# A change to a kernel

A Trainium2 kernel in Tile. Each change is traced through the code before it is run; then its result is given, and at the end why.

## The inputs

From the reference program:

~~~python
D_MODEL = 1024
BATCH = 1
SEQ = 512
DEPTH = 2
GRID_W = 64
CTX_LEN = 256
ALPHA = (2 * DEPTH) ** 0.25
BETA = (8 * DEPTH) ** -0.25
LN_EPS = 1e-6
D_FF = ((math.ceil(8 * D_MODEL / 3) + 255) // 256) * 256
RWKV_HEAD = 64
D_A = 3 * D_MODEL // 4
H_A = D_A // RWKV_HEAD
DECAY_LORA = 64
ICL_LORA = 64
GATE_LORA = 128
GN_EPS = 64e-5
D_B = D_MODEL - D_A
POOL_WINDOWS = (2, 4, 8, 16)
POOL_GROUP = D_B // len(POOL_WINDOWS)
C_RW = 3 * D_A + 2 * DECAY_LORA + 2 * ICL_LORA + GATE_LORA
D_IN_EVEN = C_RW + D_B
NA_HEAD = 64
H_C = D_MODEL // NA_HEAD
NA_KH = 8
NA_KW = 16
N_EVEN = (DEPTH + 1) // 2
N_ODD = DEPTH // 2
kernel_name = 'rwkv7_pool_natten_hybrid_dit'
_drawn_inputs = setup_inputs
def setup_inputs(seed: int = 0) -> dict:
    key = jax.random.key(seed)
    ks = jax.random.split(key, 32)
    D = D_MODEL
    f32 = jnp.float32
    def n(k, shape, s):
        return jax.random.normal(k, shape, f32) * s
    return {
        'x': n(ks[0], (BATCH, SEQ, D), 1.0),
        'c': n(ks[1], (BATCH, D), 1.0),
        'ctx': n(ks[2], (BATCH, CTX_LEN, D), 1.0),
        'c_ctx': n(ks[3], (D,), 1.0),
        'ada_w': n(ks[4], (DEPTH, D, 6 * D), 0.5 * D ** -0.5),
        'ada_b': n(ks[5], (DEPTH, 6 * D), 0.02),
        'ln_g': 1.0 + n(ks[6], (DEPTH, 2, D), 0.05),
        'ln_b': n(ks[7], (DEPTH, 2, D), 0.02),
        'ffn_w1': n(ks[8], (DEPTH, D, D_FF), D ** -0.5),
        'ffn_w3': n(ks[9], (DEPTH, D, D_FF), D ** -0.5),
        'ffn_w2': n(ks[10], (DEPTH, D_FF, D), BETA * D_FF ** -0.5),
        'ev_w_in': n(ks[11], (N_EVEN, D, D_IN_EVEN), D ** -0.5),
        'ev_shift_mu': jax.random.uniform(ks[12], (N_EVEN, 2, C_RW), f32, 0.0, 0.5),
        'ev_w0': jax.random.uniform(ks[13], (N_EVEN, 2, D_A), f32, -6.5, -1.5),
        'ev_w2': n(ks[14], (N_EVEN, 2, DECAY_LORA, D_A), 0.5 * DECAY_LORA ** -0.5),
        'ev_a0': n(ks[15], (N_EVEN, 2, D_A), 0.1),
        'ev_a2': n(ks[16], (N_EVEN, 2, ICL_LORA, D_A), 0.5 * ICL_LORA ** -0.5),
        'ev_g2': n(ks[17], (N_EVEN, GATE_LORA, D_A), GATE_LORA ** -0.5),
        'ev_k_k': 0.85 + n(ks[18], (N_EVEN, D_A), 0.05),
        'ev_k_a': 1.0 + n(ks[19], (N_EVEN, D_A), 0.05),
        'ev_r_k': n(ks[20], (N_EVEN, H_A, RWKV_HEAD), 0.1),
        'ev_lnx_g': 1.0 + n(ks[21], (N_EVEN, D_A), 0.05),
        'ev_lnx_b': n(ks[22], (N_EVEN, D_A), 0.02),
        'ev_pool_w': n(ks[23], (N_EVEN, len(POOL_WINDOWS), POOL_GROUP, POOL_GROUP), POOL_GROUP ** -0.5),
        'ev_pool_scale': 1.0 + n(ks[24], (N_EVEN, D_B), 0.1),
        'ev_w_out': n(ks[25], (N_EVEN, D, D), BETA * D ** -0.5),
        'od_w_in': n(ks[26], (N_ODD, D, 3 * D), D ** -0.5),
        'od_rpb': n(ks[27], (N_ODD, H_C, 2 * NA_KH - 1, 2 * NA_KW - 1), 0.05),
        'od_w_out': n(ks[28], (N_ODD, D, D), BETA * D ** -0.5),
    }
def setup_inputs(seed=0):
    import zlib
    import numpy as np
    out = dict(_drawn_inputs(seed))
    spreads = {}
    factors = {'ctx': 3.487,
     'ada_b': 5.532,
     'ev_w2': 8.0,
     'ev_a0': 8.0,
     'ev_a2': 7.004,
     'ev_k_k': 22.896,
     'ev_k_a': 8.0,
     'ev_r_k': 3.707,
     'ev_lnx_g': 28.449,
     'ev_lnx_b': 64.0,
     'ev_pool_scale': 8.0,
     'od_rpb': 64.0}
    for name, (base, spread) in spreads.items():
        noise = np.random.default_rng([zlib.crc32(name.encode()), seed]).standard_normal(out[name].shape)
        drawn = base * np.exp(spread * noise) if base else spread * noise
        out[name] = __import__('jax').numpy.asarray(drawn.astype(out[name].dtype))
    for name, factor in factors.items():
        out[name] = (out[name] * factor).astype(out[name].dtype)
    return out
~~~

## The kernel

This version passes the check below. Parts that the changes do not touch are left out, as marked.

~~~python
from contextlib import ExitStack, contextmanager, nullcontext
from itertools import islice
from types import SimpleNamespace
import numpy as np
import concourse.bass as bass
import concourse.tile as tile
from concourse import mybir
F32 = mybir.dt.float32
F32R = mybir.dt.float32r
AF = mybir.ActivationFunctionType
ALU = mybir.AluOpType
AX = mybir.AxisListType
PSUM = bass.MemoryType.PSUM
P = 128
NX_, NT_, NS_, NAR_, NA1_, NR_, NY_ = 2, 5, 4, 1, 4, 3, 4
ND_, NK_, NBK_, NGO_, NAW_ = 6, 3, 2, 3, 3
ADA0 = 12
POOL_LO = 1
SETS = 9 * "0123"
STAGES = (
    "cl", "c0", "c1 C0", "c2 C1", "cp", "c3 C2 p9", "c4 C3 p9", "m4", "c5 C4 p9", "free", "m4", "C5 p9 ll", "s14 p18 a20 l0", "s14 p27 a32 l1 L0 l2", "s14 q27 a20 L1 l3 L2", "l4 L3 l5 L4 lp", "gend", "L5", "end",
)
CBG, CAHEAD, CEV, LBG, LAHEAD, LEV_ = 1, 8, 1, 0, 0, 9
CWR_, CWL_ = 3, 3
LATL, KEYL = 9, 0
REST = 1
POOL_S = 0
LEV = dict(c=1, C=2, p=0, s=0, q=1, m=4, a=5, l=5, L=5, X=2)
MIX = (0, 1, 2, 3, 6, 7, 4, 5)
D = 1024
KD = 8
TL, TC = 512, 256
T = TL + TC
NC = T // 64
FF = 22
NP = 6
ALPHA = 4.0 ** 0.25
LN_EPS = 1e-6
GN_EPS = 64e-5
DEC = float(np.exp(-0.5)) * 0.5
V_MU0, V_MU1, V_W0, V_A0, V_KK, V_KA, V_RK, V_LG, V_LB, V_PS, V_AB, V_C = 0, 21, 42, 54, 66, 72, 78, 84, 90, 96, 98, 194
V_NG, V_NB = 210, 242
V_N = 274
C_ID, C_BO, C_BO2, C_SEL, C_KS, C_A12, C_AI, C_MU, C_N = 0, 128, 256, 258, 260, 516, 644, 708, 712
def pieces():
    return ((0, TC, 1), (TC, TL, 0))
def strided(t, dims, offset=0):
    return bass.AP(t.tensor, t.offset + offset, [t.ap[0], *dims])
def chained(*gens):
    for g in gens:
        yield from g
class Kernel:
    def __init__(self, ctx, tc, a, out):
        self.ctx, self.tc, self.nc, self.a, self.out = ctx, tc, tc.nc, a, out
        self.now = 0
        self.ps = {}
        self.const = ctx.enter_context(tc.tile_pool(name="const", bufs=1))
        self.wp = ctx.enter_context(tc.tile_pool(name="wp", bufs=2))
    @contextmanager
    def level(self, level):
        tc, old = self.tc, self.now
        tc.cur_priority += (level - old) * 1000000
        self.now = level
        yield
        tc.cur_priority -= (level - old) * 1000000
        self.now = old
    def bank(self, tag, shape=None):
        t = self.ps[tag].tile([P, 512], F32, name=tag, tag=tag, bufs=self.banks[tag])
        if shape is None:
            return t
        n = int(np.prod(shape))
        names = "abcd"[: len(shape)]
        return t[:, :n].rearrange(
            "p (%s) -> p %s" % (" ".join(names), " ".join(names)), **dict(zip(names, shape))
        )
    def split(self, raw, shape, tag="w", bufs=2, pool=None):
        pool = pool or self.split_pool
        hi = pool.tile(shape, F32R, name=tag + "hi", tag=tag + "hi", bufs=bufs)
        lo = pool.tile(shape, F32R, name=tag + "lo", tag=tag + "lo", bufs=bufs)
        self.nc.scalar.copy(out=hi, in_=raw)
        (self.nc.gpsimd if POOL_LO else self.nc.vector).tensor_tensor(out=lo, in0=raw, in1=hi, op=ALU.subtract)
        return hi, lo
    def weight(self, src, shape):
        raw = self.wp.tile(shape, F32, name="wraw", tag="wraw", bufs=3)
        self.nc.sync.dma_start(out=raw, in_=src)
        return self.split(raw, shape, bufs=2)
    def mm3(self, ps, l, r, first, last, after=None):
        (lh, ll), (rh, rl) = l, r
        mm = self.nc.tensor.matmul
        with self.tc.issue_after(after.ins) if after else nullcontext():
            mm(ps, lhsT=lh, rhs=rh, start=first, stop=False)
        mm(ps, lhsT=lh, rhs=rl, start=False, stop=False)
        self.last = mm(ps, lhsT=ll, rhs=rh, start=False, stop=last)
    def setup(self):
        nc, a = self.nc, self.a
        vec = self.const.tile([P, V_N], F32, name="vec")
        nc.sync.dma_start(out=vec, in_=a.vec)
        cst = self.const.tile([P, C_N], F32, name="cst")
        nc.scalar.dma_start(out=cst, in_=a.cst)
        self.vec, self.cst = vec, cst
        self.ident = cst[:, C_ID:C_ID + 128]
        nh = self.const.tile([P, 16], F32, name="nh")
        nc.vector.memset(nh, -0.5)
        self.nhalf = nh
        self.zero = self.const.tile([P, 256], mybir.dt.bfloat16, name="zero")
        nc.vector.memset(self.zero, 0.0)
        cs = self.const.tile([P, KD, 32], F32, name="cs")
        nc.vector.memset(cs, 0.0)
        cv = vec[:, V_C:V_C + 16].rearrange("p (k i) -> p k i", i=2)
        th = self.const.tile([P, KD, 2], F32, name="th")
# ... lines 111 to 113 left out
        self.cs = cs
        self.modT = self.const.tile([P, 2, 48, 2], F32, name="modT")
# ... lines 116 to 118 left out
        om = self.const.tile([P, 21], F32, name="om")
# ... lines 120 to 122 left out
        hw = self.const.tile([P, 24], F32, name="hw")
        nc.vector.tensor_scalar(out=hw, in0=vec[:, V_W0:V_W0 + 24], scalar1=0.5, scalar2=None, op0=ALU.mult)
        self.hw0, self.ha0 = hw[:, 0:12], hw[:, 12:24]
        hk = self.const.tile([P, 12], F32, name="hk")
# ... lines 127 to 130 left out
    def ada_loads(self, groups, new):
        for layer, g in groups:
            for k in range(KD):
                w = new()
                self.nc.sync.dma_start(out=w, in_=self.a.ada_w[layer, g, :, k, :])
                yield w
# ... lines 137 to 164 left out
    def mod(self, layer, which, k, stream):
        return self.modT[:, layer, which * 8 + k, stream:stream + 1]
    def modulate(self, h, st, pools):
        nc, a = self.nc, self.a
        off, n, _ = pieces()[1 - st]
        nk, parts = KD // len(pools), []
        h[1 - st] = lambda k: tuple(x[:, k % nk, :] for x in parts[k // nk])
        for k in range(KD):
            if k % nk == 0:
                parts.append([pools[k // nk]().tile([P, nk, n], F32R, name=s) for s in ("hhi", "hlo")])
# ... lines 175 to 182 left out
            yield 1
    def project(self, h, src, piece, done):
        off, n, st = piece
        with self.level(self.now - 1):
            w = [self.weight(src[:, 4 * i:4 * i + 4, :], [P, 4, P]) for i in range(2)]
        t = self.bank("g", (n,))
        for k in range(KD):
            wk = tuple(x[:, k % 4, :] for x in w[k // 4])
            self.mm3(t, wk, h[1 - st](k), k == 0, k == KD - 1)
            yield n / T
        with self.level(self.now - 1):
            done(t)
    def shift_mix(self, ft, out):
        nc, v, n = self.nc, self.vec, out.shape[1]
        def done(p):
            nc.scalar.activation(out=out, in_=p, func=AF.Copy, scale=self.om[:, ft:ft + 1])
            for mu, o, i in ((V_MU0, 1, 0), (V_MU1, 0, 1)):
                dst = out[:, o:o + n - 1]
                nc.vector.scalar_tensor_tensor(
                    out=dst, in0=p[:, i:i + n - 1], scalar=v[:, mu + ft:mu + ft + 1], in1=dst, op0=ALU.mult, op1=ALU.add
                )
        return done
    def layer0_mix(self):
# ... lines 206 to 212 left out
        self.pt_d, self.bk_d = groups("pt", [2, P, 4, 65]), groups("bk", [2, P, 2, 4, 64])
# ... lines 214 to 218 left out
        pool = lambda st, name, **kw: st.enter_context(tc.tile_pool(name=name, bufs=1, **kw))
        psum = lambda st, name, tags, side="left": st.enter_context(self.psum(name, tags, side))
        C = [Job(self, p, 0) for p in range(0, NP, 2)]
        L = []
# ... lines 223 to 226 left out
        self.banks = {"g": 2, "k": 1, "w": 2, "c": 1, "S": 1, "y": 1, "s": 1, "v": 2}
        self.right = ExitStack()
        both, first = ExitStack(), ExitStack()
# ... lines 230 to 239 left out
        self.S0 = rp.tile([P, NP, 2, 64], F32, name="S0")
        self.PL = rp.tile([P, NP, NC, 2], F32, name="PL")
        rm = self.rm = fk.tile([P, 4, 65], mybir.dt.bfloat16, name="rm")
        nc.vector.memset(rm, 1.0)
        nc.vector.memset(rm[:, :, 0:1], 0.0)
        with self.level(1):
            z = rp.tile([P, 512], F32, name="z", tag="x", bufs=NX_)
# ... lines 247 to 251 left out
        wslot = lambda: self.wp.tile([P, 512], F32, name="wraw", tag="wraw", bufs=3)
        def new(sets):
            slots = iter(99 * [(n, t) for t in ("lh", "lh", "tok") for n in sets])
            def tile():
                n, t = next(slots)
                return self.sets[n].tile([P, 512], F32, name="aw", tag=t, bufs=4 if t == "lh" else 2)
            return tile
        for _ in self.adas([(0, g) for g in range(4)], lambda: self.bank("g"), new("0123"), 16, wslot):
# ... lines 260 to 263 left out
        for _ in self.modulate(h, 1, [lambda: self.lp[1]]):
# ... lines 265 to 267 left out
        later = chained(*(j.prep() for j in L[:1]))
# ... lines 269 to 317 left out
        for _ in L[NP - 1].readouts():
            pass
        both.close()
    def loras(self, h, piece):
        nc, a = self.nc, self.a
        for i in range(3):
            t = self.lora[piece[2]][i] = self.lp[piece[2]].tile([P, piece[1]], F32, name="lora", tag="lora", bufs=3)
            yield from self.project(h, a.w_in[18 + i], piece, self.shift_mix(18 + i, t))
            if i == 0:
                nc.scalar.activation(out=t, in_=t, func=AF.Tanh)
            if i == 2:
                nc.scalar.activation(out=t, in_=t, func=AF.Tanh, scale=0.5)
                nc.vector.tensor_scalar(out=t, in0=t, scalar1=0.5, scalar2=0.5, op0=ALU.mult, op1=ALU.add)
    def keys(self, p, groups):
        nc, a, V, fp = self.nc, self.a, self.nc.vector, self.fk
        tile = lambda nm, l=64: fp.tile([P, 4, l], F32, name=nm, tag="de", bufs=ND_)
        flat = lambda t: t.rearrange("p c l -> p (c l)")
        tt = lambda o, x, y, op=ALU.mult: V.tensor_tensor(out=o, in0=x, in1=y, op=op)
        lw = fp.tile([P, 3, 128], F32, name="lw", tag="lw", bufs=1)
        nc.sync.dma_start(out=lw, in_=a.lora[p])
        for g in groups:
            low = [by_group(l, g) for l in zip(*self.lora)]
            k, kk, r = (fp.tile([P, 4, 64], F32, name=n, tag="kr", bufs=NK_) for n in ("k", "kk", "r"))
# ... lines 341 to 343 left out
            for d in range(2):
# ... lines 345 to 350 left out
                q, bk = tile("q", 65), fp.tile([P, 2, 4, 64], F32, name="bk", tag="bkd", bufs=NBK_)
# ... lines 352 to 385 left out
    def go(self, name, n=T):
        return self.fp.tile([P, n], F32, name=name, tag="go", bufs=NGO_)
    def gemm(self, h, p, piece):
        nc, a, cst, V = self.nc, self.a, self.cst, self.nc.vector
# ... lines 390 to 392 left out
        def project(ft, name):
            t = self.go(name, n)
            yield from self.project(h, a.w_in[ft], piece, self.shift_mix(ft, t))
            nc.sync.dma_start(out=self.rkv_d[ft][st], in_=t)
            return t
# ... lines 398 to 402 left out
        with self.level(self.now - 1):
# ... lines 404 to 406 left out
            nr = self.rp.tile([P, 2 * nt], F32, name="nr", tag="nr", bufs=2)
# ... lines 408 to 420 left out
    def pools(self, h, piece):
        for g in range(2):
            yield from self.project(h, self.a.w_in[21 + g], piece, self.pool_tile(g, piece))
    def at(self, level, gen):
        while True:
            with self.level(level):
                c = next(gen, None)
            if c is None:
                return
            yield c
    def emit(self, *parts):
        live = [[level, iter(g), n, 0.0] for level, g, n in parts if n]
        while live:
            e = min(live, key=lambda e: e[3] / e[2])
            with self.level(e[0]):
                c = next(e[1], None)
            if c is None:
                live.remove(e)
            else:
                e[3] += c
    @contextmanager
    def psum(self, name, tags, side="left"):
        with self.tc.tile_pool(name=name, bufs=1, space=PSUM, side=side) as ps:
            for t in tags:
                self.ps[t] = ps
            yield
    def pool_tile(self, g, piece):
        nc, a, vec = self.nc, self.a, self.vec
        V = nc.vector
        off, n, _ = piece
        pooled = self.go("pooled", n)
        nc.sync.dma_start(out=pooled, in_=a.inv_count[g][:, off:off + n])
        pw = self.rp.tile([P, 64], F32, name="pw", tag="pw", bufs=1)
        nc.sync.dma_start(out=pw, in_=a.pool_w[g])
        def done(ps):
            W = n + 16
# ... lines 457 to 475 left out
            for h in range(2):
                rows = slice(64 * h, 64 * h + 64)
                nc.tensor.matmul(pp[rows, :], lhsT=pw[rows, :], rhs=pooled[rows, :], start=True, stop=True)
            nc.scalar.activation(out=b[0][:, 0:n], in_=pp, func=AF.Copy, scale=vec[:, V_PS + g:V_PS + g + 1])
            for i in range(n // 256):
                nc.gpsimd.dma_start(out=self.mix_d[6 + g][off // 256 + i], in_=b[0][:, 256 * i:256 * i + 256])
        return done
    def norm_constants(self):
        nc, cp = self.nc, self.const
        self.ones = cp.tile([P, P], F32, name="ones")
        nc.vector.memset(self.ones, 1.0 / D)
        lng, lnb = (self.vec[:, v:v + 32].rearrange("p (w k) -> p w k", k=KD) for v in (V_NG, V_NB))
        self.ab = cp.tile([P, 4, 2, KD], F32, name="ab")
        for i, v in enumerate((lng, lnb)):
            nc.vector.tensor_scalar(out=self.ab[:, :, i], in0=v, scalar1=ALPHA, scalar2=None, op0=ALU.mult)
        self.lng, self.lnb = lng, lnb
        self.AB = cp.tile([P, 3, 2, KD, 2], F32, name="AB")
    def join_norm(self, i):
        V = self.nc.vector
        layer, sh = ((0, 3), (1, 0), (1, 3))[i]
        m = lambda w: self.modT[:, layer, 8 * w:8 * w + 8, :]
        wide = lambda t: t.unsqueeze(2).broadcast_to([P, KD, 2])
        A, B = self.AB[:, i, 0], self.AB[:, i, 1]
        V.tensor_tensor(out=A, in0=m(sh + 1), in1=wide(self.lng[:, i]), op=ALU.mult)
        V.tensor_tensor(out=B, in0=m(sh + 1), in1=wide(self.lnb[:, i]), op=ALU.mult)
        V.tensor_tensor(out=B, in0=B, in1=m(sh), op=ALU.add)
    def context(self, wide, pool):
        f = self.cx = Flow(self, pool, "c", 0, TC, 1, "s", CBG, wide=wide, slots=dict(t=3, ln=4, f=2, wraw=CWR_, whi=3, wlo=CWL_))
        f.load()
        f.mix()
        self.join_norm(0)
        for part in (f.mixer_out(0, self.a.w_out, MIX), f.ffn(0, pool, 5, 6)):
            for _ in part:
                pass
    def context_keys(self, pool, after):
        nc, a, f = self.nc, self.a, self.cx
        self.kc = []
        f.lo = nc.vector
        yield from f.normed(1)
        for m in range(KD):
            kc = tuple(pool.tile([P, TC], F32R, name="kc%s%d" % (s, m)) for s in ("hi", "lo"))
            ps = f.bank()
            yield from f.column(ps, a.wk[m], KD, f.act, after=after)
            nc.scalar.copy(out=kc[0], in_=ps)
            nc.vector.tensor_tensor(out=kc[1], in0=ps, in1=kc[0], op=ALU.subtract)
            self.kc.append(kc)
        self.vc = pool.tile([P, 2, D], F32, name="vc")
        yield from self.value_tiles(f, lambda t, cs: self.vc[:, t, cs], lambda: self.bank("v"))
    def value_tiles(self, f, dst, bank):
        nc, a = self.nc, self.a
        for half in range(2):
            cs = slice(512 * half, 512 * half + 512)
            banks = [bank() for _ in range(f.n // P)]
            for k in range(KD):
                w = f.weight(a.wv[k, :, cs], [P, 512])
                for t, b in enumerate(banks):
                    self.mm3(b, tuple(x[:, k, P * t:P * t + P] for x in f.h), w, k == 0, k == KD - 1)
                    yield 1
            for t, b in enumerate(banks):
                (nc.vector.tensor_copy if t % 2 else nc.scalar.copy)(out=dst(t, cs), in_=b)
    def values(self, ap, f):
        nc = self.nc
        v = ap.tile([P, 4, D], F32, name="v")
        vs = ap.tile([P, 3, D], F32, name="vs")
        yield from self.value_tiles(f, lambda t, cs: v[:, t, cs], lambda: self.next_bank())
        for t in range(3):
            nc.sync.dma_start(out=vs[0:64, t, :], in_=v[64:128, t, :])
            nc.sync.dma_start(out=vs[64:128, t, :], in_=v[0:64, t + 1, :])
        self.v = v, vs
    def next_bank(self):
        self.turn += 1
        return self.bank("yw"[self.turn % 2])
    def queries(self, ap, f, m):
        nc, a = self.nc, self.a
        V = nc.vector
        new = lambda nm, n: [ap.tile([P, n], F32R, name=nm + s, tag=nm + s, bufs=2) for s in ("hi", "lo")]
        q, k = self.qk[m] = new("q", TL), new("k", TL)
        for j, src in enumerate((a.wq, a.wk)):
            ps = self.bank("w", (TL,))
            yield from f.column(ps, src[m], KD, f.act)
            if j:
                nc.scalar.copy(out=k[0], in_=ps)
                V.tensor_tensor(out=k[1], in0=ps, in1=k[0], op=ALU.subtract)
            else:
                nc.scalar.mul(out=q[0], in_=ps, mul=0.125)
                V.scalar_tensor_tensor(out=q[1], in0=ps, scalar=0.125, in1=q[0], op0=ALU.mult, op1=ALU.subtract)
    def attention(self, ap, f, m, o):
        nc, a = self.nc, self.a
        V, mm = nc.vector, nc.tensor.matmul
        v, vs = self.v
        (q, k), kc, vc = self.qk[m], self.kc[m], self.vc
        bm = []
        for j in range(2):
            run = ap.tile([P, 272], F32, name="run", tag="run", bufs=2)
            for hf in range(2):
                off = 16 + (2 * m + j) * 480 + 8 * hf
                src = bass.AP(a.rpb.tensor, a.rpb.offset + off, [[32, 8], [1, 8], [1, 272]])
                nc.sync.dma_start(out=run[64 * hf:64 * hf + 64, :], in_=src)
            b = ap.tile([P, 3, 256], F32, name="bm", tag="bm", bufs=3)
            for ty in range(3):
                nc.gpsimd.tensor_tensor(out=b[:, ty], in0=run[:, 8 * ty:8 * ty + 256], in1=self.mask[:, ty], op=ALU.add)
            bm.append(b)
        po = self.bank("s", (4, P))
        for cb in range(4):
            ty = (0, 1, 1, 2)[cb]
            gs = (0, 1, 3, 4)[cb]
            sT = [None] * 2
            for j in range(2):
                hd = slice(64 * j, 64 * j + 64)
                ps = self.bank("y")
                lq = tuple(x[hd, cb * P:cb * P + P] for x in q)
                self.mm3(ps[:, 0:256], lq, tuple(x[hd, 64 * gs:64 * gs + 256] for x in k), True, True)
                self.mm3(ps[:, 256:512], lq, tuple(x[hd, :] for x in kc), True, True)
                loc = ps[:, 0:256].rearrange("p (g r c) -> p g r c", g=4, r=8)
                V.tensor_tensor(
                    out=loc, in0=loc, in1=bm[j][:, ty, ::-1].rearrange("p (r g c) -> p g r c", g=4, r=8), op=ALU.add
                )
                mx = ap.tile([P, 2], F32, name="mx", tag="mx", bufs=4)
                V.tensor_reduce(out=mx[:, 0:1], in_=ps, axis=AX.X, op=ALU.max, negate=True)
                s = f.tmp("s")
                nc.scalar.activation(out=s, in_=ps, func=AF.Exp, bias=mx[:, 0:1], accum_out=mx[:, 1:2])
                V.reciprocal(out=mx[:, 1:2], in_=mx[:, 1:2])
                nc.gpsimd.tensor_scalar(out=s, in0=s, scalar1=mx[:, 1:2], scalar2=0.0, op0=ALU.mult, op1=ALU.add)
                pt = self.bank("v", (4, P))
                for i in range(4):
                    nc.tensor.transpose(out=pt[:, i, :], in_=s[:, i * P:i * P + P], identity=self.ident)
                sT[j] = f.tmp("sT", "ln").rearrange("p (i t) -> p i t", i=4)
                nc.scalar.copy(out=sT[j], in_=pt)
                yield 1
            for i in range(4):
                for j in range(2):
                    if i < 2:
                        src = v[:, gs // 2 + i] if gs % 2 == 0 else vs[:, gs // 2 + i]
                    else:
                        src = vc[:, i - 2]
                    hc = slice((2 * m + j) * 64, (2 * m + j) * 64 + 64)
                    mm(po[64 * j:64 * j + 64, cb, :], lhsT=src[:, hc], rhs=sT[j][:, i, :], start=i == 0, stop=i == 3)
            if cb % 2:
                cs = slice(P * cb - P, P * cb + P)
                done = po[:, cb - 1:cb + 1].rearrange("p c t -> p (c t)")
                if m < KD - 1:
                    nc.scalar.copy(out=o[:, m, cs], in_=done)
                else:
                    hi, lo = f.act(m)
                    nc.scalar.copy(out=hi[:, cs], in_=done)
                    V.tensor_tensor(out=lo[:, cs], in0=done, in1=hi[:, cs], op=ALU.subtract)
    def mixed(self, f, o):
        for k in range(KD - 1):
            hi, lo = f.act(k)
            self.nc.scalar.copy(out=hi, in_=o[:, k, :])
            self.nc.vector.tensor_tensor(out=lo, in0=o[:, k, :], in1=hi, op=ALU.subtract)
            yield 1
    def latents(self, right):
        nc, a, tc, ctx = self.nc, self.a, self.tc, self.ctx
        self.turn = 0
        pool = lambda st, name, side="left": st.enter_context(tc.tile_pool(name=name, bufs=1, side=side))
        kv = pool(ctx, "kv")
        psl = self.psum("psl", "y")
        self.banks["y"] = 3
        ctx.enter_context(psl)
        f = Flow(self, pool(ctx, "lp"), "l", TC, TL, 0, "ywywy", LBG, dict(t=3, ln=4, f=2, whi=3, wlo=3))
        f.load()
        f.mix()
        run = lambda g: [None for _ in g]
        with self.level(LATL):
            run(f.mixer_out(0, a.w_out, MIX))
        with ExitStack() as st:
            gp = pool(st, "gp")
            new = lambda: gp.tile([P, 512], F32, name="aw", tag="aw", bufs=NAW_)
            md = lambda: gp.tile([P, 512], F32, name="md", tag="aw", bufs=NAW_)
            self.emit((LATL, f.ffn(0, gp, 4, 5), 528), (LATL, self.adas([(1, g) for g in range(12)], lambda: self.bank("v"), new, NAW_ - 1, md), 150))
            last = self.last
            self.join_norm(1)
            self.join_norm(2)
            with self.level(KEYL):
                run(self.context_keys(kv, last))
            run(f.normed(1))
        right.close()
        with ExitStack() as st:
            ap = pool(st, "ap")
            self.mask = ap.tile([P, 3, 256], F32, name="mask")
            nc.scalar.dma_start(out=self.mask, in_=a.mask)
            self.qk = [None] * KD
            o = ap.tile([P, KD, TL], F32, name="o")
            run(self.values(ap, f))
            run(self.queries(ap, f, 0))
            for m in range(KD):
                parts = [(0, self.attention(ap, f, m, o), 8)]
                if m + 1 < KD:
                    parts.append((0, self.queries(ap, f, m + 1), 16))
                else:
                    parts.append((0, self.mixed(f, o), 7))
                self.emit(*parts)
        run(f.mixer_out(2, a.w_out1))
        run(f.ffn(1, pool(ctx, "gp1"), 11, 16))
        run(f.normed(3, True))
    def run(self):
        self.setup()
        self.layer0_mix()
        self.latents(self.right)
class Flow:
    def __init__(self, kern, pool, prefix, off, n, stream, banks, bg, slots, wide=None):
        self.K, self.nc, self.pool, self.prefix = kern, kern.nc, pool, prefix
        self.ahead, self.ev = (CAHEAD, CEV) if stream else (LAHEAD, LEV_)
        self.off, self.n, self.stream, self.banks, self.bg = off, n, stream, banks, bg
        self.slots, self.turn, self.halves = slots, 0, []
        self.lo = kern.nc.gpsimd if stream else kern.nc.vector
        wide = self.wide = wide or pool
        self.xz = wide.tile([P, KD, n], F32, name=prefix + "xz")
        self.h = tuple(wide.tile([P, KD, n], F32R, name=prefix + s) for s in ("hhi", "hlo"))
    def tmp(self, name, tag="t"):
        return self.pool.tile([P, self.n], F32, name=name, tag=self.prefix + tag, bufs=self.slots[tag])
    def bank(self, n=None):
        self.turn += 1
        n = n or self.n
        if len(self.banks) > 1:
            return self.K.bank(self.banks[self.turn % len(self.banks)], (n,))
        if not self.halves:
            self.halves.append(self.K.bank(self.banks, (2, 256)))
        return self.halves[0][:, self.turn % 2, 0:n]
    def load(self):
        nc = self.nc
        for k in range(KD):
            nc.sync.dma_start(out=self.xz[:, k, :], in_=self.K.a.xp[:, k, self.off:self.off + self.n])
            nc.gpsimd.tensor_scalar(
                out=self.xz[:, k, :], in0=self.xz[:, k, :], scalar1=ALPHA, scalar2=0.0, op0=ALU.mult, op1=ALU.add
            )
    def act(self, k):
        return tuple(x[:, k, :] for x in self.h)
    def weight(self, src, shape):
        tile = lambda s, t: self.wide.tile(shape, t, name="w" + s, tag=self.prefix + "w" + s, bufs=self.slots["w" + s])
        with self.K.level(self.ahead):
            return self.fetch(tile, src, shape)
    def fetch(self, tile, src, shape):
        raw = tile("raw", F32) if self.stream else self.K.wp.tile(shape, F32, name="wraw", tag="wraw", bufs=3)
        hi, lo = tile("hi", F32R), tile("lo", F32R)
        self.nc.sync.dma_start(out=raw, in_=src)
        self.nc.scalar.copy(out=hi, in_=raw)
        self.lo.tensor_tensor(out=lo, in0=raw, in1=hi, op=ALU.subtract)
        return hi, lo
    def column(self, ps, src, nk, act, order=None, after=None):
        w, order = {}, order or range(nk)
        for k in order:
            i = k // 4
            if i not in w:
                w[i] = self.weight(src[:, 4 * i:min(4 * i + 4, nk), :], [P, min(4, nk - 4 * i), P])
            self.K.mm3(ps, tuple(x[:, k % 4, :] for x in w[i]), act(k), k == order[0], k == order[-1], after)
            yield 1
    def gated(self, layer, which, m, ps):
        z = self.xz[:, m, :]
        self.nc.vector.scalar_tensor_tensor(
            out=z, in0=ps, scalar=self.K.mod(layer, which, m, self.stream), in1=z, op0=ALU.mult, op1=ALU.add
        )
    def sums(self, m):
        K, nc = self.K, self.nc
        V, G = nc.vector, nc.gpsimd
        tt = lambda o, x, y, op, e=V: e.tensor_tensor(out=o, in0=x, in1=y, op=op)
        z = [self.xz[:, k, :] for k in range(KD)]
        if m == 0:
            pm = self.bank()
            nc.tensor.matmul(pm, lhsT=K.ones, rhs=z[0], start=True, stop=True)
            s = self.tmp("s", "ln")
            nc.scalar.mul(out=s, in_=pm, mul=float(KD))
            for k in range(KD):
                tt(z[k], z[k], s, ALU.subtract, G if k else V)
        sq = self.tmp("sq") if m else self.tmp("s2", "ln")
        nc.scalar.activation(out=sq, in_=z[m], func=AF.Square)
        if m == 0:
            self.s1, self.s2 = self.tmp("s1", "ln"), sq
        elif m == 1:
            tt(self.s1, z[0], z[1], ALU.add)
# ... lines 747 to 750 left out
    def normed(self, i, last=False):
        K, nc, n = self.K, self.nc, self.n
        V, G = nc.vector, nc.gpsimd
        tt = lambda o, x, y, op, e=V: e.tensor_tensor(out=o, in0=x, in1=y, op=op)
        z = [self.xz[:, k, :] for k in range(KD)]
        nt = n // P
        p2 = self.bank(2 * nt)
        mu, sv = self.tmp("mu", "ln"), self.pool.tile([P, 2, nt], F32, name="sv", tag=self.prefix + "sv", bufs=1)
        for t in range(nt):
            for j, x in enumerate((self.s1, self.s2)):
                nc.tensor.matmul(
                    p2[:, 2 * t + j:2 * t + j + 1], lhsT=x[:, t * P:t * P + P], rhs=K.ones[:, 0:1], start=True, stop=True
                )
        V.tensor_copy(sv.rearrange("p j t -> p t j"), p2.rearrange("p (t j) -> p t j", j=2))
        p1 = self.bank()
        nc.tensor.matmul(p1, lhsT=K.ones, rhs=self.s1, start=True, stop=True)
        mean, rs = sv[:, 0], sv[:, 1]
        tt(mean, mean, mean, ALU.mult)
        V.scalar_tensor_tensor(out=rs, in0=rs, scalar=LN_EPS, in1=mean, op0=ALU.add, op1=ALU.subtract)
        tt(rs, rs, K.nhalf[:, 0:nt], ALU.pow, G)
        nc.scalar.copy(out=mu, in_=p1)
        pr = self.bank()
        for t in range(nt):
            nc.tensor.matmul(
                pr[:, t * P:t * P + P], lhsT=rs[:, t:t + 1].broadcast_to([P, P]), rhs=K.ident, start=True, stop=True
            )
        rs = self.tmp("rs", "ln")
        nc.scalar.copy(out=rs, in_=pr)
        yield 1
        for k in range(KD):
            nk = self.tmp("n")
            tt(nk, z[k], mu, ALU.subtract, G if k % 2 else V)
            tt(nk, nk, rs, ALU.mult)
            raw = self.tmp("raw")
            if last:
                nc.scalar.activation(
                    out=raw, in_=nk, func=AF.Identity, scale=K.lng[:, i, k:k + 1], bias=K.lnb[:, i, k:k + 1]
                )
                nc.sync.dma_start(out=K.out[:, k, :], in_=raw)
                continue
            st = self.stream
            nc.scalar.activation(
                out=raw, in_=nk, func=AF.Identity, scale=K.AB[:, i, 0, k, st:st + 1], bias=K.AB[:, i, 1, k, st:st + 1]
            )
            if not (st and i):
                G.tensor_scalar(
                    out=z[k], in0=nk, scalar1=K.ab[:, i, 0, k:k + 1], scalar2=K.ab[:, i, 1, k:k + 1], op0=ALU.mult, op1=ALU.add
                )
            hi, lo = self.act(k)
            nc.scalar.copy(out=hi, in_=raw)
            tt(lo, raw, hi, ALU.subtract)
            yield 1
    def mixer_out(self, i, src, order=None):
        layer = i // 2
        for m in range(KD):
            ps = self.bank()
            yield from self.column(ps, src[m], KD, self.act, order)
            with self.K.level(self.ev):
                self.gated(layer, 2, m, ps)
            with self.K.level(self.bg):
                self.sums(m)
        with self.K.level(self.bg):
            yield from self.normed(i)
# ... lines 814 to 826 left out
    def ffn(self, layer, gp, per, bufs):
        K, nc, n, a = self.K, self.nc, self.n, self.K.a
        for f0 in range(0, FF, per):
            fs = range(f0, min(f0 + per, FF))
            g = {}
            for f in fs:
                pl = [self.bank() for _ in range(2)]
                for ps, src in zip(pl, (a.w1, a.w3)):
                    yield from self.column(ps, src[layer, f], KD, self.act)
                g[f] = gp.tile([P, 2, n], F32R, name="g", tag=self.prefix + "g", bufs=bufs)
                with K.level(self.ev):
                    sl = self.tmp("sl", "f")
                    nc.scalar.activation(out=sl, in_=pl[0], func=AF.Silu)
                    nc.vector.tensor_tensor(out=sl, in0=sl, in1=pl[1], op=ALU.mult)
                    nc.scalar.copy(out=g[f][:, 0], in_=sl)
                    nc.vector.tensor_tensor(out=g[f][:, 1], in0=sl, in1=g[f][:, 0], op=ALU.subtract)
            for m in range(KD):
                ps = self.bank()
                yield from self.column(ps, a.w2[layer, m][:, fs[0]:fs[-1] + 1, :], len(fs), lambda k: (g[f0 + k][:, 0], g[f0 + k][:, 1]))
                with K.level(self.ev):
                    self.gated(layer, 5, m, ps)
                if fs[-1] == FF - 1:
                    with K.level(self.bg):
                        self.sums(m)
class Job:
    def __init__(self, kern, pair, sg, after=None):
        self.K, self.nc, self.pair, self.sg, self.after = kern, kern.nc, pair, sg, after
        self.hd = [slice(0, 64), slice(64, 128)]
        self.v = "v" if sg else "w"
    def m(self, l, nm, shape, n=1):
        return self.sets[l].tile([P, *shape], F32, name=nm, tag=nm, bufs=n)
    def x(self, nm, shape):
        return self.K.rp.tile([P, *shape], F32, name=nm, tag="x", bufs=NX_)
    def t(self, nm, shape):
        return self.K.rp.tile([P, *shape], F32, name=nm, tag="t", bufs=NT_)
    def s(self, nm, shape=(4, 64)):
        return self.K.rp.tile([P, *shape], F32, name=nm, tag="s", bufs=NS_)
    def prep(self):
        self.sets = []
        yield from self.head()
        yield from self.inverse()
    def head(self):
        K, nc, hd = self.K, self.nc, self.hd
        V = nc.vector
        self.turn = K.jobs % 2
        K.jobs += 1
        self.AR = K.rp.tile([P, 16, 64], F32, name="AR", tag="AR", bufs=NAR_)
# ... lines 874 to 877 left out
        ST = self.ST = [K.rp.tile([P, 2, 4, 2, 64], F32, name="ST", tag="ST", bufs=4) for h in range(2)]
# ... lines 879 to 907 left out
    def value_group(self, l, p):
        K, nc, hd, sg = self.K, self.nc, self.hd, self.sg
        v, vr = self.s("v", (256,)), self.s("vr", (256,))
        nc.sync.dma_start(out=v, in_=by_group(K.rkv_d[12 + p], sg))
        vs = v
# ... lines 913 to 916 left out
        pt = K.bank("w", (2, 2, 2, 64))
# ... lines 918 to 922 left out
        for q in range(2):
            for h in range(2):
                self.evac(self.ST[h][hd[1 - h], l, q::2], pt[hd[q], :, :, h, :], q == h)
    def evac(self, out, in_, act):
        if act:
            self.nc.scalar.copy(out=out, in_=in_)
        else:
            self.nc.vector.tensor_copy(out, in_)
    def scores(self, l, d, bk):
        K, nc, hd, cst = self.K, self.nc, self.hd, self.K.cst
        V, LH = nc.vector, self.LH[l][d]
        tt = lambda o, x, y, op=ALU.mult: V.tensor_tensor(out=o, in0=x, in1=y, op=op)
        m_ks = cst[:, C_KS + 128 * d:C_KS + 128 * d + 128].unsqueeze(1)
        if d == 0:
            self.RB[l], self.A1[l] = self.m(l, "RB", (8, 64)), K.rp.tile([P, 8, 64], F32, name="A1", tag="A1", bufs=NA1_)
        us, du = slice(8 * l + 4 * d, 8 * l + 4 * d + 4), slice(4 * d, 4 * d + 4)
        ps = [K.bank("w", (4, 128)) for _ in range(2)]
# ... lines 940 to 948 left out
        nc.scalar.copy(out=self.AR[:, us], in_=pb[:, :, 0:64])
# ... lines 950 to 954 left out
        K, nc, hd = self.K, self.nc, self.hd
        pt = K.bank("w", (2, 4, 64))
# ... lines 957 to 968 left out
    def inverse(self):
        K, nc, hd, cst = self.K, self.nc, self.hd, self.K.cst
        V = nc.vector
        tt = lambda o, x, y: V.tensor_tensor(out=o, in0=x, in1=y, op=ALU.mult)
        red = lambda o, x, neg=True: V.tensor_reduce(out=o, in_=x, axis=AX.X, op=ALU.add, negate=neg)
        L, X, XT, pr = (self.t(n, (256,)) for n in ("L", "X", "XT", "pr"))
# ... lines 975 to 987 left out
        Z = K.rp.tile([P, 8, 8], F32, name="Z", tag="Z", bufs=1)
# ... lines 989 to 997 left out
        nc.scalar.copy(out=XT.rearrange("p (j t) -> p j t", t=16), in_=X.rearrange("p (t j) -> p j t", t=16))
        Tm = [self.t("T", (8, 64)) for _ in range(2)]
        TT = self.TT = [self.m(l, "TT", (8, 64)) for l in range(2)]
        for src, t, dst in ((X, td[0], Tm), (XT, td[1], TT)):
# ... lines 1002 to 1007 left out
        mm = nc.tensor.matmul
        lo = [slice(64 * h, 64 * h + 32) for h in range(2)]
# ... lines 1010 to 1012 left out
        def s1(g):
            px = K.bank(self.v, (8, 64))
            for u, h in uh:
                mm(px[hd[h], u, :], lhsT=A1[g][hd[h], u, :], rhs=Tm[g][hd[h], u, :], start=True, stop=True)
            X1[g] = self.t("X1", (8, 64))
            nc.scalar.copy(out=X1[g], in_=px)
        def s2(g):
            p1 = K.bank(self.v, (8, 32))
            for u, h in uh:
                mm(p1[lo[h], u, :], lhsT=TT[g][lo[h], u, 0:32], rhs=X1[g][lo[h], u, 0:32], start=True, stop=True,
                   tile_position=(64 * h, 64 * h))
            for h in range(2):
                V.tensor_tensor(out=Tm[g][lo[h], :, 0:32], in0=Tm[g][lo[h], :, 0:32], in1=p1[lo[h]], op=ALU.subtract)
        def s3(g):
            p2 = K.bank(self.v, (8, 64))
            for u, h in uh:
                mm(p2[hd[h], u, :], lhsT=X1[g][hd[h], u, :], rhs=TT[g][hd[h], u, :], start=True, stop=True)
            V.tensor_tensor(out=TT[g], in0=TT[g], in1=p2, op=ALU.subtract)
        def s4(g):
            p3 = K.bank(self.v, (8, 32))
            for u, h in uh:
                mm(p3[up[h], u, :], lhsT=A1[g][lo[h], u, 32:64], rhs=Tm[g][lo[h], u, 0:32], start=True, stop=True,
                   tile_position=(64 * h, 64 * h + 32))
            for h in range(2):
                nc.scalar.copy(out=Tm[g][up[h], :, 0:32], in_=p3[up[h]])
        def s5(g):
            p4 = K.bank(self.v, (8, 32))
            for u, h in uh:
                mm(p4[lo[h], u, :], lhsT=Tm[g][up[h], u, 0:32], rhs=TT[g][up[h], u, 32:64], start=True, stop=True,
                   tile_position=(64 * h + 32, 64 * h))
            for h in range(2):
                nc.scalar.mul(out=TT[g][lo[h], :, 32:64], in_=p4[lo[h]], mul=-1.0)
# ... lines 1045 to 1048 left out
    def chain(self):
        K, nc, hd, p, sg = self.K, self.nc, self.hd, self.pair, self.sg
        V = nc.vector
        LH, TOK, RB, TT, ST = self.LH, self.TOK, self.RB, self.TT, self.ST
        mm = nc.tensor.matmul
# ... lines 1054 to 1056 left out
        for si in range(4):
# ... lines 1058 to 1061 left out
            g = K.rp.tile([P, 2, 2, 64], F32, name="g", tag="g", bufs=2)
# ... lines 1063 to 1102 left out
            for d in range(2):
                key = p, grp(d, sg)
                if key not in K.Y:
                    own = sg and p == 2
                    K.Y[key] = (K.yp if own else K.rp).tile([P, 2, 4, 64], F32, name="Y", tag="Y", bufs=2)
# ... lines 1108 to 1113 left out
    def readouts(self):
        K, nc, hd, rp = self.K, self.nc, self.hd, self.K.rp
        V = nc.vector
        tt = lambda o, x, y, op=ALU.mult: V.tensor_tensor(out=o, in0=x, in1=y, op=op)
        tile = lambda nm: rp.tile([P, 4, 64], F32, name=nm, tag="ro", bufs=NR_)
        for l, g in [(l, g) for g in ((1, 2) if self.sg else (0,)) for l in range(2)]:
# ... lines 1120 to 1126 left out
            st = rp.tile([P, 4, 6], F32, name="st", tag="st", bufs=2)
            mv = rp.tile([P, 4, 2], F32, name="mv", tag="mv", bufs=2)
# ... lines 1129 to 1156 left out
def grp(d, q):
    return (q, (0, 2, 1)[q])[d]
def rev(s):
    return 3 - s if s < 4 else 15 - s
def by_group(streams, g):
    return streams[0][:, 256 * g - 256:256 * g] if g else streams[1]
# ... lines 1163 to 1180 left out
def _inv_count():
    out = np.zeros((2, P, T), np.float32)
    for i, w in enumerate((2, 4, 8, 16)):
        for off, n, _ in pieces():
            t = np.arange(n)
            cnt = np.clip(t + w // 2, 0, n) - np.clip(t - w // 2, 0, n)
            out[i // 2, 64 * (i % 2):64 * (i % 2) + 64, off:off + n] = (1.0 / cnt).astype(np.float32)
    return out
def _mask():
    out = np.zeros((P, 3, 8, 32), np.float32)
    for ty, (c0, k0) in enumerate(((0, 0), (16, 8), (48, 32))):
        for h in range(2):
            for c in range(8):
                col = c0 + 8 * h + c
                s = min(max(col - 8, 0), 48)
                kc = k0 + np.arange(32)
                out[64 * h + c:64 * h + 64:8, ty] = np.where((kc >= s) & (kc < s + 16), 0.0, -1e30)
    return out.reshape(P, 3, 256)[:, :, ::-1]
def layout(x, c, ctx, c_ctx, ada_w, ada_b, ln_g, ln_b, ffn_w1, ffn_w3, ffn_w2, ev_w_in, ev_shift_mu, ev_w0, ev_w2,
           ev_a0, ev_a2, ev_g2, ev_k_k, ev_k_a, ev_r_k, ev_lnx_g, ev_lnx_b, ev_pool_w, ev_pool_scale, ev_w_out,
           od_w_in, od_rpb, od_w_out):
    A = np.asarray
# ... lines 1203 to 1230 left out
def kernel(**inputs):
# ... lines 1232 to 1235 left out
    args = {
        n: nc.dram_tensor(n, v.shape, mybir.dt.from_np(v.dtype), kind="ExternalInput").ap() for n, v in arrays.items()
    }
    out = nc.dram_tensor("out", (P, KD, TL), F32, kind="ExternalOutput").ap()
# ... lines 1240 to 1246 left out
~~~

## The check

Each version is built for the chip and then run in the instruction-level simulator with its race detector on. The run must end, and the outputs must be finite and agree with the reference within bounds. A version can fail by a data race, a semaphore race, a deadlock, NaN or inf, wrong values, a read of memory that it has not written, or a refusal by the build. The simulator fills memory that was never written with NaN and refuses most reads of bytes that still belong to an earlier tile. Tile gives a tile its slot at its first write; tiles of one tag take their slots in the order in which the code first writes them, while other ready work may be reordered; a deadlock over slots is found when the kernel is built. The race detector takes semaphore waits and drains, with what follows from them, as order. Queue order serves between TensorE's matmuls and transposes, except in the row-tile case below; on another engine it does not order a compute instruction's write after an earlier compute instruction's read, whatever the distance. It also counts as data races, when nothing orders them, two engines on one PSUM bank and 32-partition quadrant, reads included; two matmuls from different row tiles of one tiling mode into one bank and quadrant; and two Pool instructions in which different Q7 cores both read or both write the same 16 partitions, the cores being counted from each operand's start partition. A wait on an engine's compute instruction covers its earlier compute instructions. Most reads of SBUF or PSUM bytes last written under another tensor's name are refused, padding included.

## Change 1, to the kernel above

~~~diff
--- before.py
+++ after.py
@@ -24,6 +24,7 @@
 CWR_, CWL_ = 3, 3
 LATL, KEYL = 9, 0
 REST = 1
+ALEAD = 6
 POOL_S = 0
 LEV = dict(c=1, C=2, p=0, s=0, q=1, m=4, a=5, l=5, L=5, X=2)
 MIX = (0, 1, 2, 3, 6, 7, 4, 5)
@@ -559,66 +560,104 @@
             else:
                 nc.scalar.mul(out=q[0], in_=ps, mul=0.125)
                 V.scalar_tensor_tensor(out=q[1], in0=ps, scalar=0.125, in1=q[0], op0=ALU.mult, op1=ALU.subtract)
-    def attention(self, ap, f, m, o):
+    def biases(self, ap, m):
         nc, a = self.nc, self.a
-        V, mm = nc.vector, nc.tensor.matmul
-        v, vs = self.v
-        (q, k), kc, vc = self.qk[m], self.kc[m], self.vc
-        bm = []
+        bm = self.bm[m] = []
         for j in range(2):
             run = ap.tile([P, 272], F32, name="run", tag="run", bufs=2)
             for hf in range(2):
                 off = 16 + (2 * m + j) * 480 + 8 * hf
                 src = bass.AP(a.rpb.tensor, a.rpb.offset + off, [[32, 8], [1, 8], [1, 272]])
                 nc.sync.dma_start(out=run[64 * hf:64 * hf + 64, :], in_=src)
-            b = ap.tile([P, 3, 256], F32, name="bm", tag="bm", bufs=3)
+            b = ap.tile([P, 3, 256], F32, name="bm", tag="bm", bufs=4)
             for ty in range(3):
                 nc.gpsimd.tensor_tensor(out=b[:, ty], in0=run[:, 8 * ty:8 * ty + 256], in1=self.mask[:, ty], op=ALU.add)
             bm.append(b)
-        po = self.bank("s", (4, P))
-        for cb in range(4):
-            ty = (0, 1, 1, 2)[cb]
-            gs = (0, 1, 3, 4)[cb]
-            sT = [None] * 2
-            for j in range(2):
-                hd = slice(64 * j, 64 * j + 64)
-                ps = self.bank("y")
-                lq = tuple(x[hd, cb * P:cb * P + P] for x in q)
-                self.mm3(ps[:, 0:256], lq, tuple(x[hd, 64 * gs:64 * gs + 256] for x in k), True, True)
-                self.mm3(ps[:, 256:512], lq, tuple(x[hd, :] for x in kc), True, True)
-                loc = ps[:, 0:256].rearrange("p (g r c) -> p g r c", g=4, r=8)
-                V.tensor_tensor(
-                    out=loc, in0=loc, in1=bm[j][:, ty, ::-1].rearrange("p (r g c) -> p g r c", g=4, r=8), op=ALU.add
-                )
-                mx = ap.tile([P, 2], F32, name="mx", tag="mx", bufs=4)
-                V.tensor_reduce(out=mx[:, 0:1], in_=ps, axis=AX.X, op=ALU.max, negate=True)
-                s = f.tmp("s")
-                nc.scalar.activation(out=s, in_=ps, func=AF.Exp, bias=mx[:, 0:1], accum_out=mx[:, 1:2])
-                V.reciprocal(out=mx[:, 1:2], in_=mx[:, 1:2])
-                nc.gpsimd.tensor_scalar(out=s, in0=s, scalar1=mx[:, 1:2], scalar2=0.0, op0=ALU.mult, op1=ALU.add)
-                pt = self.bank("v", (4, P))
-                for i in range(4):
-                    nc.tensor.transpose(out=pt[:, i, :], in_=s[:, i * P:i * P + P], identity=self.ident)
-                sT[j] = f.tmp("sT", "ln").rearrange("p (i t) -> p i t", i=4)
-                nc.scalar.copy(out=sT[j], in_=pt)
-                yield 1
-            for i in range(4):
-                for j in range(2):
-                    if i < 2:
-                        src = v[:, gs // 2 + i] if gs % 2 == 0 else vs[:, gs // 2 + i]
-                    else:
-                        src = vc[:, i - 2]
-                    hc = slice((2 * m + j) * 64, (2 * m + j) * 64 + 64)
-                    mm(po[64 * j:64 * j + 64, cb, :], lhsT=src[:, hc], rhs=sT[j][:, i, :], start=i == 0, stop=i == 3)
-            if cb % 2:
-                cs = slice(P * cb - P, P * cb + P)
-                done = po[:, cb - 1:cb + 1].rearrange("p c t -> p (c t)")
-                if m < KD - 1:
-                    nc.scalar.copy(out=o[:, m, cs], in_=done)
-                else:
-                    hi, lo = f.act(m)
-                    nc.scalar.copy(out=hi[:, cs], in_=done)
-                    V.tensor_tensor(out=lo[:, cs], in0=done, in1=hi[:, cs], op=ALU.subtract)
+    def block(self, calls):
+        first = None
+        for c in calls:
+            with self.tc.issue_after(first.ins) if first else nullcontext():
+                i = c()
+            first = first or i
+    def probabilities(self, ap, m, cb):
+        nc = self.nc
+        V, mm = nc.vector, nc.tensor.matmul
+        (q, k), kc, bm = self.qk[m], self.kc[m], self.bm[m]
+        ty, gs = (0, 1, 1, 2)[cb], (0, 1, 3, 4)[cb]
+        banks = [self.bank("y") for _ in range(2)]
+        def score(j, c, i):
+            hd = slice(64 * j, 64 * j + 64)
+            r, cs = (kc, slice(0, TC)) if c else (k, slice(64 * gs, 64 * gs + 256))
+            return lambda: mm(
+                banks[j][:, 256 * c:256 * c + 256], lhsT=q[i == 2][hd, cb * P:cb * P + P], rhs=r[i == 1][hd, cs], start=i == 0, stop=i == 2
+            )
+        self.block([score(j, c, i) for c in range(2) for i in range(3) for j in (1, 0)])
+        out = []
+        for j in range(2):
+            ps = banks[j]
+            loc = ps[:, 0:256].rearrange("p (g r c) -> p g r c", g=4, r=8)
+            V.tensor_tensor(
+                out=loc, in0=loc, in1=bm[j][:, ty, ::-1].rearrange("p (r g c) -> p g r c", g=4, r=8), op=ALU.add
+            )
+            mx = ap.tile([P, 2], F32, name="mx", tag="mx", bufs=6)
+            V.tensor_reduce(out=mx[:, 0:1], in_=ps, axis=AX.X, op=ALU.max, negate=True)
+            s = ap.tile([P, 512], F32, name="s", tag="s", bufs=6)
+            nc.scalar.activation(out=s, in_=ps, func=AF.Exp, bias=mx[:, 0:1], accum_out=mx[:, 1:2])
+            V.reciprocal(out=mx[:, 1:2], in_=mx[:, 1:2])
+            nc.gpsimd.tensor_scalar(out=s, in0=s, scalar1=mx[:, 1:2], scalar2=0.0, op0=ALU.mult, op1=ALU.add)
+            out.append(s)
+        self.probs[m, cb] = out
+    def turned(self, f, m, cb):
+        nc = self.nc
+        s = self.probs.pop((m, cb))
+        pt = [self.bank("v", (4, P)) for _ in range(2)]
+        turn = lambda j, i: lambda: nc.tensor.transpose(out=pt[j][:, i, :], in_=s[j][:, i * P:i * P + P], identity=self.ident)
+        self.block([turn(j, i) for j in (1, 0) for i in range(4)])
+        out = self.sT[m, cb] = []
+        for j in (1, 0):
+            out.insert(0, f.tmp("sT", "ln").rearrange("p (i t) -> p i t", i=4))
+            nc.scalar.copy(out=out[0], in_=pt[j])
+    def weighted(self, f, m, cb, o):
+        nc = self.nc
+        V, mm = nc.vector, nc.tensor.matmul
+        v, vs = self.v
+        sT, gs = self.sT.pop((m, cb)), (0, 1, 3, 4)[cb]
+        po = self.po[:, cb // 2, cb % 2]
+        def part(i, j):
+            src = self.vc[:, i - 2] if i > 1 else (vs if gs % 2 else v)[:, gs // 2 + i]
+            hc = slice((2 * m + j) * 64, (2 * m + j) * 64 + 64)
+            return lambda: mm(po[64 * j:64 * j + 64, :], lhsT=src[:, hc], rhs=sT[j][:, i, :], start=i == 0, stop=i == 3)
+        self.block([part(i, j) for i in range(4) for j in range(2)])
+        if cb % 2:
+            cs = slice(P * cb - P, P * cb + P)
+            done = self.po[:, cb // 2].rearrange("p c t -> p (c t)")
+            if m < KD - 1:
+                nc.scalar.copy(out=o[:, m, cs], in_=done)
+            else:
+                hi, lo = f.act(m)
+                nc.scalar.copy(out=hi[:, cs], in_=done)
+                V.tensor_tensor(out=lo[:, cs], in0=done, in1=hi[:, cs], op=ALU.subtract)
+    def attention(self, ap, f, o):
+        self.bm, self.probs, self.sT = {}, {}, {}
+        self.po = self.bank("s", (2, 2, P))
+        steps = [(m, cb) for m in range(KD) for cb in range(4)]
+        later = chained(*(self.queries(ap, f, m) for m in range(1, KD)), self.mixed(f, o))
+        more = lambda n: [None for _ in islice(later, n)]
+        self.biases(ap, 0)
+        self.probabilities(ap, *steps[0])
+        more(ALEAD)
+        for i in range(len(steps) + 1):
+            if i < len(steps) and steps[i][1] == 0 and steps[i][0] < KD - 1:
+                self.biases(ap, steps[i][0] + 1)
+            if i + 1 < len(steps):
+                self.probabilities(ap, *steps[i + 1])
+            more(2)
+            if i < len(steps):
+                self.turned(f, *steps[i])
+            if i:
+                self.weighted(f, *steps[i - 1], o)
+            more(2)
+        more(99)
     def mixed(self, f, o):
         for k in range(KD - 1):
             hi, lo = f.act(k)
@@ -659,13 +698,7 @@
             o = ap.tile([P, KD, TL], F32, name="o")
             run(self.values(ap, f))
             run(self.queries(ap, f, 0))
-            for m in range(KD):
-                parts = [(0, self.attention(ap, f, m, o), 8)]
-                if m + 1 < KD:
-                    parts.append((0, self.queries(ap, f, m + 1), 16))
-                else:
-                    parts.append((0, self.mixed(f, o), 7))
-                self.emit(*parts)
+            self.attention(ap, f, o)
         run(f.mixer_out(2, a.w_out1))
         run(f.ffn(1, pool(ctx, "gp1"), 11, 16))
         run(f.normed(3, True))
~~~

### Trace

1. The hunks, in order.
 - `ALEAD = 6`: a count of generator steps.
 - `biases`: the old head of `attention`. It fills `self.bm[m]`; tag `bm` goes from 3 to 4 slots.
 - `block`: issues a list of matmuls behind the first one through `issue_after`.
 - `probabilities`: two `y` banks, scores with j interleaved; `mx` goes from 4 to 6 slots; `s` moves from `f.tmp` to an `ap` tag with 6 slots of 2 KiB.
 - `turned`: two `v` banks, two `sT` tiles in tag `ln`.
 - `weighted`: one `s` bank `self.po`, shape (2, 2, 128), kept for all m; writes `o` or `f.act(7)`.
 - `attention`: 32 steps pipelined, with `queries` 1..7 and `mixed` drawn from one generator by `more`.
 - `latents`: one call replaces the `emit` loop.

2. Space: does `ap` still fit? Bytes per partition in `ap`:
 - `mask` 3072, `o` 16384, `v` 16384, `vs` 12288
 - q/k hi and lo: 4 x 2 x 2048 = 16384
 - `run` 2176, `bm` 12288, `mx` 48, `s` 12288

 The sum is 91312. Pool `lp` holds 3 x 16384 = 49152, then 6144 (`t`), 8192 (`ln`), 4096 (`f`), 12288 (`whi`, `wlo`) and 32, giving 79904. `kv` holds 16384 + 8192 = 24576. `wraw` takes 6144. The printed constants take about 7756. The total is 209692 against 224 - 16 KiB = 212992, the usable size in the Trainium skill's SBUF page. About 3300 bytes remain for hidden constants and padding. Which pool `split_pool` names is left out, so this cannot be closed to the byte. The printed lines show it fitting.

3. `probabilities`: do the interleaved scores break PSUM rules? j=1 uses partitions 64–127 and `banks[1]`; j=0 uses 0–63 and `banks[0]`. The two row tiles are in different banks. Inside one bank, the c=0 group ends at i=2 before c=1 starts. The c=1 start clears bits and not data, as the Trainium skill's PSUM page says, so columns 0–255 survive. `q[i == 2]` with `r[i == 1]` gives hi·hi, hi·lo, lo·hi. Closed.

4. Can `y` with 3 banks jam? A step takes two banks. The next step takes the third, then one freed by an earlier `exp`. That `exp` needs finished scores, DVE adds, the DVE max and `bm`, none of it behind the waiting matmul. `s`: at most steps i and i+1 are live, 4 of 6. No cycle.

5. `turned` and `weighted`: `ln` has 4 slots. At i=1 `turned` makes two while step 0's two live, 4 in all; `weighted(0)` then frees two before i=2 asks. Transposes use all 128 rows, each bank written by one group. `po` halves j=0 and j=1 lie on different quadrants, so a start on one leaves the other's bits alone. `po` is reused at the next m: the ACT copy of `self.po[:, cb // 2]` and later PE writes belong to one tensor, and Tile serializes pairs of engines on the same bank. Closed.

6. `bm`: `biases(1)` is at i=0, so m=0 and m=1 occupy 4 slots. `biases(2)` is at i=4; m=0's last reader, `probabilities(0, 3)`, was issued at i=2. `bm[7]` is made at i=24 and first read at i=27. Closed.

7. Are q and k written before `probabilities` reads them? `queries` yields 8 + 8 = 16 times, and its last copies run on the call after the 16th yield, so queries 1..n finish at call 16n + 1. Calls consumed at the start of iteration i are 6 + 4i. `probabilities(1, 0)` is issued at i=3, after 18 calls; 17 are needed. For m=7 it is at i=27, after 114; 113 are needed. This closes with one call to spare. On slot reuse, q of m=2 is first written at call 25, and `probabilities(0, 3)` is issued after 14 calls, so the old q has its last reader by then.

8. `mixed` follows in the same generator: does it read `o` only after `weighted` has written it? `queries(7)` yields on calls 97 to 112. Call 113 runs its tail and `mixed` k=0. So `mixed` k runs on call 113 + k:
 - k=0 at call 113
 - k=3 at call 116
 - k=5 at call 118
 - k=6 at call 119

 `o[:, k]` is completed by `weighted(k, 3)`, step 4k + 3, issued at i = 4k + 4. For k=5 this is i=24. Call 118 is the last call of i=27, since i=27 starts after 114 and makes four calls. That read is later than its write.

9. The last one, k=6. Iteration 28 starts with 6 + 112 = 118 calls used. Its code order is `probabilities(ap, *steps[29])`, then `more(2)`, then `turned(f, *steps[28])`, then `weighted(f, *steps[27], o)`. The first `more(2)` makes call 119, which is k=6: `self.nc.scalar.copy(out=hi, in_=o[:, k, :])` reads all 512 columns of `o[:, 6]`. Step 27 is (6, 3), and only `weighted(6, 3)`, later in that iteration, runs `nc.scalar.copy(out=o[:, m, cs], in_=done)` with cs = 256..511.

10. Could the count be off by one? `islice(later, n)` takes exactly n items and pulls no extra. `chained` adds no yield. `column` yields once per k, and `queries` has no other yield. The start is `more(ALEAD)` = 6, then two and two per iteration. For k=6 to fall after `weighted(6, 3)`, call 119 would have to be in the second `more(2)` of i=28, which makes calls 121 and 122. The count stands.

11. Could Tile reorder the pair? Dependencies are recorded in the order instructions are written, so the read is seen first and the later write becomes a write after a read. The scheduler must keep the read ahead. `o` is written only by `weighted`, and `weighted(6, 1)` wrote only columns 0–255 of row 6. So columns 256–511 of `o[:, 6]` have never been written under the name `o` at that read. The bytes hold NaN or an earlier pool's data, and the simulator refuses such a read. The hi and lo tiles for k=6 would take those bytes into `mixer_out`.

12. Weighing. Banks, slots and query timing close. The space total is near the limit but fits on what is printed, leaving a small chance of a build refusal. The early read of `o[:, 6, 256:512]` is fixed by program order and is met on every schedule. NaN downstream would come only after the read itself. The forecast is a read of memory never written, or still holding another tile's data.

Verdict before the run: it reads memory that it has not written, or goes out of bounds (chance of passing: 4 in 100).

### Result

The version read memory that it had not written, or went out of bounds.

~~~text
RuntimeError: Attempt to read data for sbuf tensor o_18442 (id: 2804) accessed memory that's potentially conflicting with
  - g_17185 (line 869, 
~~~

## Trying a fix

Step 9 found it: call 119, `mixed` k=6, comes before `weighted(6, 3)`. `o_18442` is the tile `o`, whose columns 256–511 of row 6 are still unwritten; `g_17185` is an earlier tile, likely from `ffn`. The message is cut after its line 869.

~~~diff
--- before.py
+++ after.py
@@ -652,5 +652,5 @@
             if i + 1 < len(steps):
                 self.probabilities(ap, *steps[i + 1])
-            more(2)
+            more(2 if i < len(steps) - 4 else 0)
             if i < len(steps):
                 self.turned(f, *steps[i])
~~~

Iteration 28 starts with 118 calls used and now draws none before `weighted(6, 3)`; call 119 falls to its second draw, after the write. Iterations 0 to 27 keep their counts, so queries still finish one call early, and rows 0 to 5 of `o` stay complete. No slot or byte is added. The build already passed its slots and space; what remains is a race or value fault that the early read may have hidden. Chance of passing: 86 in 100.

The patched version passed the check.

The run confirms that moving call 119 behind `weighted(6, 3)` is enough; the patched version was not run on a chip. The patch cures the fault: `mixed` k=6 now copies a finished row. It gives up the filler draw between `probabilities` and `turned` in iteration 28; later iterations have nothing left to draw. The tries' "likely from `ffn`" can be firmed: counting lines in the version with change 1 applied, 869 is `g[f] = gp.tile(...)` there.

## Why change 1 failed

The check's own rule decides: most reads of bytes last written under another tensor's name are refused, and this copy of `o[:, 6]` is one of them. Tile's dependency tracking follows program order and cannot supply a write that comes later.

Formerly the `emit` call for m = 6 drained `attention` before `mixed` started.

The code settles that a chip would be harmed: stale bytes would enter `f.act(6)` and then `mixer_out`. Not run there.

The trace in hindsight. The forecast was right. Steps 8 and 9 decided it, by counting calls, and their counts hold.

Step 2 rested partly on left-out lines (`split_pool`, hidden constants). The result settles that doubt: the kernel built and ran as far as the read. The message also settles step 11's "NaN or an earlier pool's data" as the latter. The patched version keeps the banks, slots and query timing of steps 3 to 7, and its pass bears out their closing. The trace named no second fault, and none showed.

To carry over. When separate loops are merged into one pipeline that draws filler work from a chained generator by fixed counts, number each draw and check that each filler item's reads come after the pipelined stage that writes them, the last item included.
